# A change to a kernel

A Trainium2 kernel in Tile. Each change is traced through the code before it is run; then its result is given, and at the end why.

## The inputs

From the reference program:

~~~python
D_MODEL = 1024
BATCH = 1
SEQ = 1024
DEPTH = 1
CTX_LEN = 256
GRID_W = 64
EPS = 1e-6
ATT_HEADS = 8
ATT_KV_HEADS = 2
ATT_GROUP = ATT_HEADS // ATT_KV_HEADS
ATT_HEAD_DIM = 64
WINDOW = 128
ATT_BLOCK = 128
ROPE_BASE = 10000.0
ROPE_AXIS_DIM = ATT_HEAD_DIM // 2
ML_HEADS = 4
ML_V_DIM = 128
ML_QK_DIM = 64
ML_CHUNK = 64
ML_CONV = 3
ATT_WIDTH = ATT_HEADS * ATT_HEAD_DIM
ATT_KV_WIDTH = ATT_KV_HEADS * ATT_HEAD_DIM
ML_WIDTH = ML_HEADS * ML_V_DIM
ML_QK_WIDTH = ML_HEADS * ML_QK_DIM
ML_GATES = 4 * ML_HEADS
MIX_WIDTH = ATT_WIDTH + ML_WIDTH
FFN_HIDDEN = -(-8 * D_MODEL // (3 * 256)) * 256
COLS = (ATT_WIDTH, ATT_KV_WIDTH, ATT_KV_WIDTH, ML_QK_WIDTH, ML_QK_WIDTH, ML_WIDTH, ML_WIDTH, ML_GATES)
IN_WIDTH = sum(COLS)
SPLIT_AT = tuple(sum(COLS[:i + 1]) for i in range(len(COLS) - 1))
kernel_name = 'hymba_style_mlstm_swa_sandwich_adaln_block'
_drawn_inputs = setup_inputs
def setup_inputs(seed: int = 0) -> dict:
    key = jax.random.key(seed)
    ks = jax.random.split(key, 20)
    nrm = lambda k, shape, s: jax.random.normal(k, shape, jnp.float32) * s
    fgt = jnp.linspace(3.0, 6.0, ML_HEADS, dtype=jnp.float32)
    zh = jnp.zeros((ML_HEADS,), jnp.float32)
    gate_base = jnp.concatenate([zh, fgt, zh, fgt])
    return {
        'x': nrm(ks[0], (BATCH, SEQ, D_MODEL), 1.0),
        'c': nrm(ks[1], (BATCH, D_MODEL), 1.0),
        'ctx': nrm(ks[2], (BATCH, CTX_LEN, D_MODEL), 1.0),
        'c_ctx': nrm(ks[3], (D_MODEL,), 1.0),
        'w_ada': nrm(ks[4], (DEPTH, D_MODEL, 6 * D_MODEL), 0.5 * D_MODEL ** -0.5),
        'b_ada': nrm(ks[5], (DEPTH, 6 * D_MODEL), 0.02),
        'g_pre_mix': 1.0 + nrm(ks[6], (DEPTH, D_MODEL), 0.05),
        'w_in': nrm(ks[7], (DEPTH, D_MODEL, IN_WIDTH), D_MODEL ** -0.5),
        'w_conv_qk': nrm(ks[8], (DEPTH, ML_CONV, 2 * ML_QK_WIDTH), ML_CONV ** -0.5),
        'b_gates': gate_base[None, :] + nrm(ks[9], (DEPTH, ML_GATES), 0.1),
        'attn_sink': nrm(ks[10], (DEPTH, ATT_HEADS), 0.5),
        'g_mlstm_out': 1.0 + nrm(ks[11], (DEPTH, ML_WIDTH), 0.05),
        'w_out': nrm(ks[12], (DEPTH, MIX_WIDTH, D_MODEL), MIX_WIDTH ** -0.5),
        'g_post_mix': 1.0 + nrm(ks[13], (DEPTH, D_MODEL), 0.05),
        'g_pre_ffn': 1.0 + nrm(ks[14], (DEPTH, D_MODEL), 0.05),
        'w_ffn_in': nrm(ks[15], (DEPTH, D_MODEL, 2 * FFN_HIDDEN), D_MODEL ** -0.5),
        'w_ffn_out': nrm(ks[16], (DEPTH, FFN_HIDDEN, D_MODEL), FFN_HIDDEN ** -0.5),
        'g_post_ffn': 1.0 + nrm(ks[17], (DEPTH, D_MODEL), 0.05),
    }
def setup_inputs(seed=0):
    import zlib
    import numpy as np
    out = dict(_drawn_inputs(seed))
    spreads = {}
    factors = {'g_pre_mix': 2.849,
     'attn_sink': 64.0,
     'g_mlstm_out': 4.108,
     'g_post_mix': 3.656,
     'g_pre_ffn': 2.853,
     'g_post_ffn': 3.802}
    for name, (base, spread) in spreads.items():
        noise = np.random.default_rng([zlib.crc32(name.encode()), seed]).standard_normal(out[name].shape)
        drawn = base * np.exp(spread * noise) if base else spread * noise
        out[name] = __import__('jax').numpy.asarray(drawn.astype(out[name].dtype))
    for name, factor in factors.items():
        out[name] = (out[name] * factor).astype(out[name].dtype)
    return out
~~~

## The kernel

This version passes the check below. Parts that the changes do not touch are left out, as marked.

~~~python
from contextlib import ExitStack
import numpy as np
import concourse.bacc as bacc
import concourse.bass as bass
import concourse.tile as tile
from concourse import mybir
from concourse.bass_utils import run_bass_kernel_spmd
F32 = mybir.dt.float32
F32R = mybir.dt.float32r
AF = mybir.ActivationFunctionType
ALU = mybir.AluOpType
PSUM = bass.MemoryType.PSUM
ADD, SUB, MUL, MAX, MIN = ALU.add, ALU.subtract, ALU.mult, ALU.max, ALU.min
P = 128
D = 1024
KT = D // P
S = 1024
NT = S // P
L = 256
NC_ = L // P
# ... lines 21 to 23 left out
NEG = -1.0e30
PW = 642
TILES = ["mk0", "mk1", "ak", "mq0", "mq1", "aq0", "aq1", "aq2", "aq3", "mo0", "mo1", "mo2", "mo3"]
CUP, CLO, CSEL, CIND = 0, 128, 256, 384
NCONST = 448
VSIL, VCONV, VGML, VBADA, VGPM, VGPF = 0, 16, 28, 32, 64, 72
VID = 80
NVEC = VID + P
PLAN_ML = ("T0 A0 A1 A2 A3 T1 T2 T3 V0 N0 T4 z V1 w s N1 x p l", "T0 A0 A1 A2 A3 T1 T2 V0 N0 T3 M0 T4 z V1 w s M1 O N1 x p l")
PLAN = ("T0 A0 A1 A2 A3 T1 T2 T3 N0 T4 N1 z p l", "T0 A0 A1 A2 A3 T1 T2 T3 N0 M0 T4 N1 M1 O z p l")
PLAN13 = "T0 A0 A1 A2 A3 m T1 T2 P0 T3 N0 M0 T4 P1 N1 P2 M1 O P3 l"
NTS = 9
WR = ((1, 2), (4, 5), (6, 7), (0, 3), (14, 15), (10, 13), (12, 8), (9, 11))
# ... lines 37 to 43 stand in the diff
    dma = nc.sync.dma_start
    def open_pool(name, bufs=1, side="left", space=None):
        kw = dict(name=name, bufs=bufs, reuse_waits="tile")
        if space is not None:
            kw["space"] = space
        else:
            kw["side"] = side
# ... lines 51 to 54 left out
    def split(hi, lo, raw):
        act.copy(hi, raw)
        dve.tensor_tensor(lo, raw, hi.bitcast(F32), SUB)
    def load_split(hi, lo, src, raw):
        r = dma(raw, src)
        split(hi, lo, raw)
        return r
    def mm3(ps, a, b, first, last, more=False):
        kw = dict(skip_group_check=more)
        pe.matmul(ps, a[0], b[0], start=first, stop=False, **kw)
        pe.matmul(ps, a[0], b[1], start=False, stop=False, **kw)
        pe.matmul(ps, a[1], b[0], start=False, stop=last, **kw)
    def bcast(ap_row, n=P):
        return ap_row.broadcast_to([n, ap_row.shape[-1]])
    def hcast(t, n=4, w=P):
        return t.rearrange("p (h o) -> p h o", o=1).broadcast_to([t.shape[0], n, w])
    cp = open_pool("const")
    c = cp[1]
    cst = c.tile([P, NCONST], F32, name="cst")
    vec = c.tile([P, NVEC], F32, name="vec")
    bcr = c.tile([P, 24], F32, name="bcr")
    epst = c.tile([P, 1], F32, name="epst")
    one = c.tile([P, 1], F32, name="one")
    ones = c.tile([P, P], F32, name="ones")
    mF = c.tile([P, P], F32, name="mF")
# ... lines 80 to 87 stand in the diff
    dma(vec, vecs)
    pool.memset(epst, EPS)
    pool.memset(one, 1.0)
    pool.memset(ones, 1.0)
    ident = vec[:, VID:VID + P]
    up, lw = cst[:, CUP:CUP + P], cst[:, CLO:CLO + P]
    sel, ind = cst[:, CSEL:CSEL + P], cst[:, CIND:CIND + 64]
    act.activation(csil, vec[:, VSIL:VSIL + 16].rearrange("p (k t) -> p k t", t=2), AF.Silu)
    tc.keep_in_program_order(act.activation(st[:, 63:64], epst, AF.Sqrt))
    convw = vec[:, VCONV:VCONV + 12].rearrange("p (i t) -> p i t", t=3)
    def bcol(i):
        return vec[:, VBADA + 8 * i:VBADA + 8 * i + 8]
    gtm_d = tc.dram_tile([1, D], F32, name="gtm_d")
    rp = open_pool("R")
    def R(k, name, shape, dt=F32):
        t = rp[1].tile([P, 1152 if k < 4 else 1024], dt, name=name, tag=f"r{k}")
        n = int(np.prod(shape))
        v = t[:, 0:n]
        if len(shape) == 2:
            v = v.rearrange("p (a b) -> p a b", b=shape[1])
        elif len(shape) == 3:
            v = v.rearrange("p (a b c) -> p a b c", b=shape[1], c=shape[2])
        elif len(shape) == 4:
            v = v.rearrange("p (a b c d) -> p a b c d", b=shape[1], c=shape[2], d=shape[3])
        return v
    vp = open_pool("V")
    V = vp[1].tile([P, NT, 4, 129], F32, name="V")
    Vc = vp[1].tile([P, NC_, 4, 129], F32, name="Vc")
# ... lines 116 to 122 stand in the diff
    htp = open_pool("hT", side="right")
    hh = [htp[1].tile([P, 4, S], F32R, name=f"hh{i}") for i in range(2)]
    hl = [htp[1].tile([P, 4, S], F32R, name=f"hl{i}") for i in range(2)]
    ch, cl = [], []
    gp = open_pool("gcol")
    ucol = gp[1].tile([P, P], F32, name="ucol")
    emcol = gp[1].tile([P, P], F32, name="emcol")
# ... lines 130 to 132 left out
    w_d = tc.dram_tile([P, P], F32, name="w_d")
    p1 = open_pool("p1")
    q1 = p1[1]
    w1h = [q1.tile([P, 4, 384], F32R, name=f"w1h{i}")[:, :, 0:272] for i in range(2)]
    w1l = [q1.tile([P, 4, 384], F32R, name=f"w1l{i}")[:, :, 0:272] for i in range(2)]
    cz = q1.tile([P, KT, 32], F32, name="cz")
    pool.memset(cz, 0.0)
# ... lines 140 to 170 stand in the diff
            pts[i] = pa.tile([P, 4, P], F32, name="pt", tag="tp", bufs=2)[:, 0]
# ... lines 172 to 183 stand in the diff
        if i not in pts:
            prep_t(i)
        rw = hraw.pop(i)
        raw2[i] = [rw[:, 4 * b:4 * b + 4] for b in range(2)]
        if i >= XT:
            for k in range(KT):
                dve.scalar_tensor_tensor(rw[:, k], rw[:, k], scol[:, i // NT, k:k + 1], pts[i], MUL, MUL)
            return
        for b in range(2):
            dve.tensor_tensor(raw2[i][b], pts[i][b], hcast(scol[:, i // NT, 4 * b:4 * b + 4]), MUL)
    def prep_b(i):
        if i not in raw2:
            prep_m(i)
        q, j = (0, i) if i < NT else (1, i - NT)
# ... lines 198 to 309 stand in the diff
            sl = slice(i * P, (i + 1) * P)
            return hh[b][:, k, sl], hl[b][:, k, sl]
        sl = slice((i - NT) * P, (i - NT + 1) * P)
# ... lines 313 to 327 stand in the diff
        return ps
# ... lines 329 to 335 stand in the diff
                          bcr[:, 0:8].rearrange("p (k h) -> p k h", h=4), ADD)
        dve.tensor_tensor(G[:, 2:4, sb, :], ps[:, 8:16].rearrange("p (k h) -> p k h", h=4),
                          bcr[:, 8:16].rearrange("p (k h) -> p k h", h=4), ADD)
        act.copy(av[:, i], ps[:, 16:144].rearrange("p (g v) -> p g v", v=64))
# ... lines 340 to 346 stand in the diff
        for b in bs:
            for k in range(4):
# ... lines 349 to 391 stand in the diff
        rr = g0[0:1, 768:1024].rearrange("p (i d s h) -> p i d s h", i=2, d=2, h=4)
        v = [g1[:, 192 * i:192 * i + 192] for i in range(2)]
        mr = g1[0:1, 384:512].rearrange("p (d s h) -> p d s h", d=2, h=4)
        bl, m = g1[:, 512:514], g1[:, 514:518]
        for d in range(2):
            f = G[:, 2 * d + 1].rearrange("p s h -> p (s h)")
            dve.scalar_tensor_tensor(tm[:, d * 64:d * 64 + 64], f, -1.0, f, MUL, MIN)
        act.activation(tm, tm, AF.Exp)
        act.activation(tm, tm, AF.Ln, bias=one)
        for d in range(2):
            f = G[:, 2 * d + 1].rearrange("p s h -> p (s h)")
            dve.scalar_tensor_tensor(lf[:, d * 64:d * 64 + 64], f, 0.0, tm[:, d * 64:d * 64 + 64], MIN, SUB)
        pg = pa.tile([P, 2, P], F32, name="pg", tag="gx", bufs=2)
        for d in range(2):
            r = slice(d * 64, d * 64 + 64)
            pe.matmul(pg[r, 0, :], lf[:, r], lw if d else up, start=True, stop=True)
            pe.matmul(pg[r, 1, :], G[:, 2 * d].rearrange("p s h -> p (s h)"), ident, start=True, stop=True)
        dve.tensor_copy(b, pg[:, 0, :])
        dve.tensor_tensor(u, pg[:, 1, :], b, SUB)
        dve.tensor_tensor_scan(cm[0:64], u[0:64], u[0:64], NEG, MAX, MAX)
        for i in range(2):
            pool.memset(v[i][64:128, 128:192], NEG)
        src = v[0]
        dve.tensor_copy(src[64:128, 0:128], u[64:128])
        for k in range(7):
            sh = 1 << k
            dst = cm[64:128] if k == 6 else v[(k + 1) % 2][64:128, 0:128]
            dve.tensor_tensor(dst, src[64:128, 0:128], src[64:128, sh:128 + sh], MAX)
            src = v[(k + 1) % 2]
# ... lines 421 to 423 left out
        pr = pa.tile([1, 2, P], F32, name="pr", tag="gx", bufs=2)
        for i in range(2):
            pe.matmul(pr[0:1, i], bl[:, i:i + 1], ident, start=True, stop=True)
        pool.memset(mr, 0.0)
        dve.tensor_copy(rr.rearrange("p i d s h -> p i (d s h)"), pr)
        for d in range(2):
            for h in range(4):
                dve.tensor_tensor_scan(mr[:, d, 1:11, h], rr[:, 1, d, 0:10, h], rr[:, 0, d, 0:10, h], 0.0, MAX, ADD)
        pm = pa.tile([P, 1], F32, name="pm", tag="gx", bufs=2)
# ... lines 433 to 435 left out
        dve.scalar_tensor_tensor(c1, mc, bl[:, 1:2], bl[:, 0:1], MAX, ADD)
        dve.tensor_tensor(c1, bl[:, 0:1], c1, SUB)
        act.activation(dc, c1, AF.Exp, bias=mc)
        win, amb, uc, di = lf, v[1][:, 0:P], tm, v[0][:, 0:64]
        dve.tensor_scalar(aa, cm, mc, -1.0, MAX, MUL)
        dve.tensor_tensor(amb, aa, b, SUB)
        act.activation(win, aa, AF.Exp, bias=mc)
        dve.tensor_scalar(uc, u, c1, None, ADD)
        dma(a_d, aa)
        dma(w_d, win)
        pt = pa.tile([P, 3, P], F32, name="pgt", tag="gx", bufs=2)
        for i, t in enumerate((u, amb, uc)):
            pe.transpose(pt[:, i, :], t, ident)
        dve.tensor_copy(ucol, pt[:, 0])
        act.activation(emcol, pt[:, 1], AF.Exp)
        act.activation(wkcol, pt[:, 2], AF.Exp)
        dve.tensor_scalar(di, ind, dc, None, MUL)
        pd = pa.tile([P, 64], F32, name="pd", tag="gx", bufs=2)
# ... lines 454 to 460 left out
    def ml_weights(n):
        wt_ = R((6, 7, 8, 15, 5)[n % 5], f"w{n}", (2, 4, P))
        for d in range(2):
            s_, r0 = rows_of(n, d)
            w = wt_[:, d]
            dma(w, bcast(a_d[r0:r0 + 4, :].rearrange("(o h) t -> o (h t)", o=1)).rearrange("p (h t) -> p h t", h=4))
            for h in range(4):
                dve.scalar_tensor_tensor(w[:, h], w[:, h], ucol[:, r0 + h:r0 + h + 1], mB if d else mF, ADD, ADD)
# ... lines 469 to 471 left out
    def tload(j):
        wh = R(9 + j % 2, f"th{j}", (KT, P), F32R)
        wl = R(11 + j % 2, f"tl{j}", (KT, P), F32R)
        with tc.issue_after(xd[NI - 1].ins):
            twd[j] = load_split(wh, wl, wt[j], R(13 + j % 2, f"tw{j}", (KT, P)))
        tws[j] = wh, wl
    gates()
    for i in range(NFILL, NI):
        s2(i)
        if i in (NFILL + 1, NFILL + 2):
            tload(i - NFILL - 1)
        if i > NFILL:
            ml_weights(i - NFILL - 1)
    for n in range(NI - NFILL - 1, NT):
# ... lines 486 to 488 left out
    k2 = [akp[1].tile([P, S + L], F32R, name=f"k2_{g}") for g in range(2)]
# ... lines 490 to 493 left out
    mk = [R(4 + i, f"mk{i}", (S,)) for i in range(2)]
    mq = [R(6 + i, f"mq{i}", (S,)) for i in range(2)]
    mkc = R(8, "mkc", (4, L))
# ... lines 497 to 502 left out
    aq_d = [tc.dram_tile([8, 64, S], F32, name=f"aq_d{p}") for p in "hl"]
    def T(i, name):
        return q2.tile([P, S], F32, name=name, tag=f"s{i}")
    def tproj(j, with_ctx):
        wh, wl = tws.pop(j)
        ps = [pa.tile([P, 512], F32, name=f"t{j}_{i}", tag="mm", bufs=4) for i in range(2)]
        if with_ctx:
            ps.append(pa.tile([P, 4, P], F32, name=f"tc{j}", tag="tp", bufs=2).rearrange("p a b -> p (a b)"))
        for kt in range(KT):
            b, k = kt // 4, kt % 4
            f, l = kt == 0, kt == KT - 1
            mov = [(hh[b][:, k, i * 512:(i + 1) * 512], hl[b][:, k, i * 512:(i + 1) * 512]) for i in range(2)]
            if with_ctx:
                mov.append((ch[b][:, k, :], cl[b][:, k, :]))
            outs = [ps[0], ps[1]] + ([ps[2][:, :L]] if with_ctx else [])
            for o, m in zip(outs, mov):
                pe.matmul(o, wh[:, kt], m[0], start=f, stop=False)
                pe.matmul(o, wh[:, kt], m[1], start=False, stop=False)
            for o, m in zip(outs, mov):
                pe.matmul(o, wl[:, kt], m[0], start=False, stop=l)
        return ps
    def conv(ps, w, dsts, scale):
        for seg, d in enumerate(dsts):
            n = L if seg else S
# ... lines 527 to 529 left out
            if seg:
                act.copy(rw[:, 1:1 + L], ps[2][:, :L])
            else:
                for i in range(2):
                    act.copy(rw[:, 1 + i * 512:1 + (i + 1) * 512], ps[i])
            t = R(15, "ct", (S,))[:, :n]
            dve.tensor_scalar(t, rw[:, 0:n], w[:, 0:1], None, MUL)
            dve.scalar_tensor_tensor(t, rw[:, 1:n + 1], w[:, 1:2], t, MUL, ADD)
            dve.scalar_tensor_tensor(t, rw[:, 2:n + 2], w[:, 2:3], t, MUL, ADD)
            act.activation(d, t, AF.Silu)
            if scale != 1.0:
                pool.tensor_scalar(d, d, scale, 1.0, MUL, MUL)
    shuf = [(i + 16) % 32 for i in range(32)]
    def rope(ps, dst, scale):
        a = q2.tile([P, S + 2], F32, name="ra", tag="cr")
        b = R(15, "rb", (S,))
        for i in range(2):
            sl = slice(i * 512, (i + 1) * 512)
            act.activation(a[:, sl], ps[i], AF.Copy, scale=scale)
            dve.scalar_tensor_tensor(dst[:, sl], ps[i], scale, cost[:, sl], MUL, MUL)
        dve.stream_shuffle(b, a[:, 0:S], shuf)
        pool.tensor_tensor(b, b, sint, MUL)
        dve.tensor_tensor(dst, dst, b, ADD)
    acc = {}
    def ada_rest(sec, j):
        a = acc[sec] = T(2, f"acc{sec}")
        pool.memset(a, 0.0)
        with tc.issue_after(twd[j].ins):
            if sec == 2:
                dma(a[0:1, :], bada[:, sec * D:(sec + 1) * D])
            for kt in range(KT):
                t = T((1, 3, 4, 5, 6)[kt % 5], f"wb{sec}_{kt}")
                dma(t, wada[kt * P:(kt + 1) * P, sec * D:(sec + 1) * D])
                dve.scalar_tensor_tensor(a, t, csil[:, kt, 0:1], a, MUL, ADD)
    def ada_rest2(sec):
        a = acc[sec]
        if sec == 2:
            gr = T(1, "gr")[0:1]
            dma(gr, gqm)
            h, l, o = (q2.tile([P, S], F32R, name=f"acc{x_}", tag=f"s{n}") for x_, n in (("h", 3), ("l", 4), ("o", 5)))
            o = o[:, 0:2]
            act.copy(o, ones[:, 0:2])
            split(h, l, a)
            for i in range(2):
                sl = slice(i * 512, (i + 1) * 512)
                ps = pa.tile([2, 512], F32, name=f"ar{sec}{i}", tag="gx", bufs=2)
                pe.matmul(ps, o, h[:, sl], start=True, stop=False)
                pe.matmul(ps, o, l[:, sl], start=False, stop=True)
                dve.tensor_tensor(gr[:, sl], ps[0:1], gr[:, sl], MUL)
            dma(gtm_d, gr)
            return
        ps = pa.tile([P, KT], F32, name=f"ar{sec}", tag="gx", bufs=2)
        for kt in range(KT):
            pe.matmul(ps[:, kt:kt + 1], a[:, kt * P:(kt + 1) * P], one, start=True, stop=True)
# ... lines 584 to 626 left out
        qhl[i] = [qq.tile([P, 4, P], F32R, name=f"q{p}", tag=f"q{p}", bufs=3) for p in "hl"]
        for t, src in zip(qhl[i], aq_d):
            for d in range(2):
                qlast[0] = dma(t[64 * d:64 * d + 64].bitcast(F32), src[4 * g:4 * g + 4, :, n * P:(n + 1) * P].rearrange("h d t -> d h t")).ins
    def ml_queries(d, j, hf):
        t = qpp[1].tile([P, 4, P], F32, name=f"qb{d}{j}{hf}", tag="qb", bufs=3)
        for hb in range(2):
            r = d * 64 + 8 + 2 * j + hb + 16 * hf
            src = w_d[r:r + 13:4, :].rearrange("(o m) t -> o m t", o=1).broadcast_to([64, 4, P])
# ... lines 636 to 645 left out
    class Soft:
        def __init__(self, i):
            self.i = i
            self.n, self.g = items[i]
            self.pr = prs[i] = qpr.tile([P, 4, PW], F32, name="pr_", tag="pr", bufs=3)
# ... lines 651 to 653 left out
        def scores(self, h, early=False):
# ... lines 655 to 660 left out
            if early:
                s0, ps = 0, pa.tile([P, 512], F32, name="s", tag=("tp", "gx")[h % 2], bufs=2)
                parts = ps[:, 0:w - L], ps[:, w - L:w]
            else:
                ps = pb.tile([P, 1024], F32, name="s", tag="s", bufs=2)
                parts = ps[:, s0:512], ps[:, 512:512 + L]
# ... lines 667 to 684 left out
    def ml_load(n, parts=(0, 1, 2)):
# ... lines 686 to 707 left out
    for j, name in enumerate(TILES):
# ... lines 709 to 728 left out
        ps = tproj(j, name in ("mk0", "mk1", "ak"))
# ... lines 730 to 734 left out
        elif name == "ak":
# ... lines 736 to 740 left out
            for a, b, w, dst in ((kr, ks, S, slice(0, S)), (kc[:, 0:L], kc[:, L:2 * L], L, slice(S, S + L))):
# ... lines 742 to 744 left out
                for g in range(2):
                    act.copy(k2[g][0:64, dst], (b if g else a)[0:64])
                    lo = (a if g else b)[64:P]
# ... lines 748 to 807 left out
    psT[1].tile([P, 4, P], F32, name="pt", tag="pt", bufs=4)
    def bank():
        return psT[1].tile([P, 4, P], F32, name="pt", tag="pt", bufs=nbk[0])
# ... lines 811 to 827 left out
    def ml_values(n, d):
        wt_, qp_, hs = wts[n], qps[n], hss[n][0]
# ... lines 830 to 853 left out
    def ml_norm(n):
        hs = hss[n][0]
        sq = qa.tile([P, 4], F32, name="sq", tag="sq", bufs=2)
# ... lines 857 to 859 left out
        act.activation(sq, sq, AF.Ln, bias=epst, scale=1.0 / 128)
        act.activation(sq, sq, AF.Exp, scale=-0.5)
        pool.tensor_tensor(hs, hs, hcast(sq), MUL)
    def ml_out(n):
        hs, so = hss.pop(n)
        pt = bank()
# ... lines 866 to 868 left out
    wo_d = [tc.dram_tile([KT, P, D], F32, name=f"wo_d{p}") for p in "hl"]
    wraw = {}
    def wout_raw(i):
# ... lines 872 to 875 left out
        for k in [i] if i < 4 else [i + 1]:
            if k in WSPLIT:
                j = WSPLIT[k]
                wraw[j] = qa.tile([P, D], F32, name=f"wor{j}", tag=("wor", "woxh", "woxl")[max(k - 5, 0) % 3], bufs=1)
# ... lines 880 to 883 left out
    def wout_split(i):
        j = WSPLIT[i]
        raw = wraw.pop(j)
        if j in WTRIP:
            h, l = wraw[j] = [qa.tile([P, D], F32R, name=f"wox{p}{j}", tag=f"wox{p}", bufs=1) for p in "hl"]
# ... lines 889 to 897 left out
    class Values:
# ... lines 899 to 904 left out
        def tr(self, t):
            pt = bank()
# ... lines 907 to 914 left out
    def pv(a, b, ts, more, pin=True):
# ... lines 916 to 933 left out
        h, l = (qq.tile([P, 4, P], F32R, name=f"m{x_}{hf}", tag=f"q{x_}", bufs=3) for x_ in "hl")
        split(h, l, mix[n][:, 4 * hf:4 * hf + 4, :])
        mhl[n, hf] = h, l
    def omm(n, hf, ks):
        h, l = mhl[n, hf]
        first, last = (0, 7) if n == 0 else (4, 3)
        for k in ks:
            j = 4 * hf + k
            for i in range(2):
                sl = slice(i * 512, (i + 1) * 512)
# ... lines 944 to 1028 left out
    bh = {x: [h2p[1].tile([P, 4, 512], F32R, name=f"b{x}{p}", tag=f"b{x}{p}") for p in "hl"] for x in ("11", "21", "22")}
# ... lines 1030 to 1045 left out
        raws[p] = prp[1].tile([P, 2, KT, P], F32, name=f"wr{p}", tag="wr", bufs=2)
# ... lines 1047 to 1075 left out
    def opost1(n):
        ss, r1, _, _ = ocol(n)
# ... lines 1078 to 1082 left out
    def opost2(n):
        _, _, s2, r2 = ocol(n)
# ... lines 1085 to 1089 left out
    def otr(n):
        for b in range(2):
            pt = hx[n, b] = bank()
            for k in range(4):
                kk = 4 * b + k
                pe.transpose(pt[:, k, :], hx[n][:, kk * P:(kk + 1) * P], ident)
    def omod(n, both=False):
        for kk in range(KT):
            s_, b_ = sfc[:, kk:kk + 1], hfc[:, kk:kk + 1]
# ... lines 1099 to 1102 left out
    def bsplit(n, b):
        half, i = n // 4, n % 4
        o = bh[f"{b + 1}{half + 1}"]
        tok = slice(i * P, (i + 1) * P)
# ... lines 1107 to 1149 left out
    TSRC = {"T2": (8, 0, 0), "T1": (12, 4, 0), "T3": (0, 4, 4), "T4": (4, 0, 4)}
    def tsplit(x, kp, i0, i1, parts):
        slot, n0, k0 = TSRC[x]
        if (x, kp) not in th:
            th[x, kp] = [R(slot + 2 * kp + p, f"t{x}{p}{kp}", (2, 512), F32R) for p in range(2)]
        if (x, i0) == ("T1", 3):
            src = hx["T1"][:, 2 * kp:2 * kp + 2].rearrange("p k (i t) -> p k i t", i=1)
        else:
            src = mixt[:, n0 + i0:n0 + i1, k0 + 2 * kp:k0 + 2 * kp + 2, :].rearrange("p i k t -> p k i t")
        hi, lo = (o[:, :, i0 * P:i1 * P].rearrange("p k (i t) -> p k i t", t=P) for o in th[x, kp])
# ... lines 1160 to 1163 left out
    def tsp(x, i0, i1, parts="hl"):
# ... lines 1165 to 1238 left out
    def wop(p, x, parts="hl"):
        if x not in wops[p]:
            wops[p][x] = qw.tile([P, 2, 4, P], F32R, name=f"w{x}_{p}", tag=f"w{x}", bufs=2 if x == "22" else 1)
        w, raw = wops[p][x], wq4(p)[{"S3": 0, "S4": 1, "S1": 2, "S2": 3, "22": 3}[x]]
# ... lines 1243 to 1304 left out
    def aq4(j):
        a1, a2 = tm_[2 * j, "a"], tm_[2 * j + 1, "a"]
# ... lines 1307 to 1342 left out
    def gacc(k):
# ... lines 1344 to 1347 left out
        for i in range(2):
            sl = slice(i * 512, (i + 1) * 512)
# ... lines 1350 to 1356 left out
        h = gt["hl"] = gtp[1].tile([P, 2, D], F32R, name="ghl", tag="bt")
        split(h[:, 0], h[:, 1], gt["acc"])
    def gmul():
        for i in range(2):
            sl = slice(i * 512, (i + 1) * 512)
# ... lines 1362 to 1487 left out
    def fsrc(q):
        s_, j = q // NJ + 1, q % NJ
        lo, hi = slice(0, 512), slice(512, D)
# ... lines 1491 to 1527 left out
    for p in range(4, HT):
# ... lines 1529 to 1556 left out
        if p == HT - 2:
            gacc(KT)
# ... lines 1559 to 1601 left out
        elif not end:
# ... lines 1603 to 1608 left out
    sv, uv, vv, cv = ([t[:, i] for k in s_ for t in [R(k, f"{n}{k}", (2, 512))] for i in range(2)]
                      for n, s_ in (("s", (8, 9)), ("u", (10, 11)), ("v", (12, 13)), ("c", (14, 15))))
    xres, later = {}, []
    def fcol(n):
        return [st[:, 20 + 4 * n + i:21 + 4 * n + i] for i in range(3)]
    def half_done(n, c_, src, dst):
        if dst is not src:
            dve.tensor_tensor(dst, src, GTf[:, c_ * 512:(c_ + 1) * 512], MUL)
        act.activation(prp[1].tile([P, 512], F32, name="jk", tag="mh", bufs=2), src, AF.Square, accum_out=fcol(n)[c_])
        if dst is src:
            dve.tensor_tensor(dst, src, GTf[:, c_ * 512:(c_ + 1) * 512], MUL)
    def x1load(n):
        xres[n] = R(n, f"xr{n}", (2, 512))
        dma(xres[n].rearrange("p a b -> p (a b)"), x1_d[n * P:(n + 1) * P])
    def row_done(n, parts):
        s0, s1_, r = fcol(n)
        dve.tensor_tensor(r, s0, s1_, ADD)
        rms_r(r, r)
        row_out(n, parts)
    def row_out(n, parts):
        r = fcol(n)[2]
        for c_, t in enumerate(parts):
            dve.scalar_tensor_tensor(t, t, r, xres[n][:, c_], MUL, ADD)
            dma(out[n * P:(n + 1) * P, c_ * 512:(c_ + 1) * 512], t)
    def spost(s_, m):
        s, u, v = sv[m], uv[m], vv[m]
        if s_ == 1:
            act.copy(s, X4[m])
        elif s_ == 2:
            add(s, s, Y4[m])
            later.append(lambda: half_done(m, 0, s, s))
        elif s_ == 4:
            act.copy(u, X4[m])
        elif s_ == 5:
            act.copy(v, X4[m])
            add(v, v, Y4[m])
            later.append(lambda: half_done(4 + m, 1, v, v))
        elif s_ == 6:
            add(u, u, Y4[m])
            b_ = fcol(4 + m)[1]
            later.append(lambda: (half_done(m, 1, u, u), row_done(m, (s, u)),
                                  dve.tensor_scalar(b_, b_, 1.0 / D, EPS, MUL, ADD)))
        elif s_ == 7:
            s0, b_, r = fcol(4 + m)
            act.activation(prp[1].tile([P, 512], F32, name="jk", tag="mh", bufs=2), X4[m], AF.Square, accum_out=s0)
            act.activation(r, s0, AF.Sqrt, bias=b_, scale=1.0 / D)
            dve.tensor_tensor(cv[m], X4[m], GTf[:, 0:512], MUL)
            dve.reciprocal(r, r)
            row_out(4 + m, (cv[m], v))
    LA = 4
    for s_ in range(1, 8):
# ... lines 1660 to 1666 left out
        for j in range(NJ - KL):
# ... lines 1668 to 1686 left out
            if later:
                later.pop(0)()
# ... lines 1689 to 1704 left out
def _consts():
    f = np.float32
    c = np.zeros((P, NCONST), f)
    c[:, CUP:CUP + P] = np.triu(np.ones((P, P), f))
    c[:, CLO:CLO + P] = np.tril(np.ones((P, P), f))
    r = np.arange(P)
    head, slot, dr = r % 4, (r // 4) % 16, r // 64
    p = np.arange(P)
    c[:, CSEL:CSEL + P] = (head[:, None] % 2 == p[None, :] // 64)
    col = np.arange(64)
    cd, cs, cj = col // 32, (col // 2) % 16, col % 2
    c[:, CIND:CIND + 64] = ((dr[:, None] == cd) & (slot[:, None] == cs) & (head[:, None] // 2 == cj))
    tok = np.arange(S)
    inv = np.power(f(10000.0), -np.arange(16, dtype=f) / f(16)).astype(f)
    row, colp = (tok // 64).astype(f), (tok % 64).astype(f)
    cos, sin = np.zeros((P, S), f), np.zeros((P, S), f)
    for q in range(P):
        d = q % 64
        ang = ((row if d < 32 else colp) * inv[d % 16]).astype(f)
        cos[q] = np.cos(ang)
        sin[q] = np.sin(ang) * (-1 if d % 32 < 16 else 1)
    return c, cos, sin
def pack(i):
    a = {k: np.asarray(v) for k, v in i.items()}
    w = a["w_in"][0]
# ... lines 1730 to 1736 stand in the diff
        tiles[f"mo{j}"] = mow[:, 128 * j:128 * j + 128]
    for j in range(2):
        tiles[f"mq{j}"] = mqw[:, 128 * j:128 * j + 128]
        tiles[f"mk{j}"] = mkw[:, 128 * j:128 * j + 128]
    tiles["ak"] = akw
    def ttile(z):
        return z.reshape(KT, P, P).transpose(1, 0, 2)
    conv = a["w_conv_qk"][0]
    vec = np.concatenate(
        [np.stack([a["c"][0].reshape(KT, P), a["c_ctx"].reshape(KT, P)], 0).transpose(2, 1, 0).reshape(P, 16),
         conv.reshape(3, 4, P).transpose(2, 1, 0).reshape(P, 12),
         a["g_mlstm_out"][0].reshape(4, P).T]
        + [a["b_ada"][0].reshape(6, KT, P)[i].T for i in (0, 1, 3, 4)]
        + [a[k][0].reshape(KT, P).T for k in ("g_pre_mix", "g_pre_ffn")] + [np.eye(P, dtype=np.float32)], 1)
    wo = a["w_out"][0]
    wop = np.stack([np.concatenate([wo[64 * j:64 * j + 64], wo[256 + 64 * j:256 + 64 * j + 64]], 0) for j in range(4)]
                   + [wo[512 + 128 * j:640 + 128 * j] for j in range(4)], 0)
    fi = a["w_ffn_in"][0].reshape(KT, P, 2, HT, P).transpose(3, 2, 1, 0, 4)
    con, cos, sin = _consts()
    return {
        "x": cc(a["x"][0]), "ctx": cc(a["ctx"][0]), "vecs": cc(vec),
        "xtr": cc(np.concatenate([a["x"][0, 6 * P:], a["ctx"][0]], 0).reshape(4, P, KT, P).transpose(0, 3, 2, 1)),
# ... lines 1759 to 1765 stand in the diff
    }
def kernel(**inputs):
    ins = pack(inputs)
    nc = bacc.Bacc("TRN2", target_bir_lowering=False, num_devices=1, dynamic_dma_scratch_size=1024)
    args = {k: nc.dram_tensor(f"in_{k}", v.shape, mybir.dt.from_np(v.dtype), kind="ExternalInput").ap() for k, v in ins.items()}
    args["out"] = nc.dram_tensor("out_0", (S, D), F32, kind="ExternalOutput").ap()
    with tile.TileContext(nc, schedule_with_timeline_sim=True) as tc:
        body(tc, **args)
    r = run_bass_kernel_spmd(nc, [{f"in_{k}": v for k, v in ins.items()}], core_ids=[0])
    return np.asarray(r.results[0]["out_0"]).reshape(1, S, D)
~~~

## The check

Each version is built for the chip and then run in the instruction-level simulator with its race detector on. The run must end, and the outputs must be finite and agree with the reference within bounds. A version can fail by a data race, a semaphore race, a deadlock, NaN or inf, wrong values, a read of memory that it has not written, or a refusal by the build. The simulator fills memory that was never written with NaN and refuses most reads of bytes that still belong to an earlier tile. Tile gives a tile its slot at its first write; tiles of one tag take their slots in the order in which the code first writes them, while other ready work may be reordered; a deadlock over slots is found when the kernel is built. The race detector takes semaphore waits and drains, with what follows from them, as order. Queue order serves between TensorE's matmuls and transposes, except in the row-tile case below; on another engine it does not order a compute instruction's write after an earlier compute instruction's read, whatever the distance. It also counts as data races, when nothing orders them, two engines on one PSUM bank and 32-partition quadrant, reads included; two matmuls from different row tiles of one tiling mode into one bank and quadrant; and two Pool instructions in which different Q7 cores both read or both write the same 16 partitions, the cores being counted from each operand's start partition. A wait on an engine's compute instruction covers its earlier compute instructions. Most reads of SBUF or PSUM bytes last written under another tensor's name are refused, padding included.

## Change 1, to the kernel above

~~~diff
--- before.py
+++ after.py
@@ -37,7 +37,7 @@
 WTRIP = (3, 6, 7)
 WLOADS = {8: (3, 6), 9: (7,)}
 WSPLIT = {1: 3, 2: 6, 3: 7, 5: 0, 6: 4, 7: 1, 8: 2, 9: 5}
-def body(tc, x, ctx, xtr, vecs, bcv, bada, gqm, gqf, wada, ws1, ws2, wt, wout, wfi, wfo,
+def body(tc, x, ctx, xtr, vecs, bcv, bada, gqm, gqf, wada, wmod, wsq, wt, wout, wfi, wfo,
          const, cosc, sinc, out):
     nc = tc.nc
     pe, act, dve, pool = nc.tensor, nc.scalar, nc.vector, nc.gpsimd
@@ -80,8 +80,8 @@
     mB = c.tile([P, P], F32, name="mB")
     csil = c.tile([P, KT, 2], F32, name="csil")
     st = c.tile([P, 64], F32, name="st")
-    scol = c.tile([P, 2, KT], F32, name="scol")
-    hcol = c.tile([P, 2, KT], F32, name="hcol")
+    hs_ = c.tile([P, 2, 2, KT], F32, name="hs")
+    hcol, scol = hs_[:, 0], hs_[:, 1]
     sfc = c.tile([P, KT], F32, name="sfc")
     hfc = c.tile([P, KT], F32, name="hfc")
     c.tile([P, 32], F32, name="pad")
@@ -116,7 +116,6 @@
     vp[1].tile([P, 88], F32, name="padv")
     av = vp[1].tile([P, NT + NC_, 2, 64], F32, name="av")
     G = vp[1].tile([P, 4, 16, 4], F32, name="G")
-    pool.memset(V[:, :, :, 128:129], 1.0)
     pool.memset(G, 0.0)
     psA = open_pool("psA", space=PSUM)
     pa = psA[1]
@@ -140,31 +139,43 @@
     dve.tensor_copy(cz[:, :, 0:2], csil)
     def w2_tile(part, i, name):
         return q1.tile([P, 4 * 384], F32R, name=name, tag=f"w2{part}{i}")
-    xts, hraw, xd, w2d = {}, {}, {}, {}
+    xts, hraw, xd = {}, {}, {}
+    XT, ET, NQ_ = 6, 3, 4
+    pin = tc.keep_in_program_order
+    w2h = [w2_tile("h", b, f"w2h_{b}").rearrange("p (k n) -> p k n", k=4) for b in range(2)]
+    w2l = [w2_tile("l", b, f"w2l_{b}").rearrange("p (k n) -> p k n", k=4) for b in range(2)]
+    vf = V.rearrange("p n h v -> p (n h v)")
+    wraw = [vf[:, 1504 + 1312 * i:1504 + 1312 * (i + 1)] for i in range(2)]
+    rr = av.rearrange("p n g v -> p (n g v)")[:, 768:1280]
+    bb = st[:, 36:52].rearrange("p (s k) -> p s k", s=2)
     def rms_r(dst, ss):
         act.activation(dst, ss, AF.Sqrt, bias=epst, scale=1.0 / D)
         dve.reciprocal(dst, dst)
-    def prep_a2(i):
-        tc.keep_in_program_order(act.activation(xts[i], xts[i], AF.Copy, scale=st[:, 10 + i:11 + i]))
-    def prep_a(i, parts=(0, 1)):
+    last = None
+    def chain(f, *z):
+        nonlocal last
+        with tc.issue_after(last) if last is not None else ExitStack():
+            last = f(*z).ins
+    def prep_l(i):
         j = i - NT
         xt = xts[i] = R(4 + i % 4, f"xt{i}", (D,))
         xd[i] = dma(xt, x[i * P:(i + 1) * P] if i < NT else ctx[j * P:(j + 1) * P])
-        hraw[i] = R((2, 3)[i] if i < 2 else (12, 13, 8, 9, 10, 11)[i % 6], f"hraw{i}", (KT, P))
-        if i >= XT:
-            with tc.issue_after(w2d[min(i - XT, 1)]):
-                dma(hraw[i], xtr[i - XT])
-        sq = act.activation(xt if i >= XT else hraw[i].rearrange("p a b -> p (a b)"), xt, AF.Square, accum_out=st[:, i:i + 1])
-        if i > 1:
-            tc.keep_in_program_order(sq)
-        if 1 not in parts:
-            tc.keep_in_program_order(act.activation(st[:, 10 + i:11 + i], st[:, i:i + 1], AF.Sqrt, bias=epst, scale=1.0 / D))
-            return
-        rms_r(st[:, 10 + i:11 + i], st[:, i:i + 1])
+        hraw[i] = R((0, 1, 2, 3, 10, 11, 12, 13, 8, 9)[i], f"hraw{i}", (KT, P))
+        return xd[i]
+    def prep_c(i):
+        xt, r = xts[i], st[:, 10 + i:11 + i]
+        q = act.activation(xt if i >= XT else hraw[i].rearrange("p a b -> p (a b)"), xt, AF.Square, accum_out=st[:, i:i + 1])
+        if i:
+            pin(q)
+        pin(act.activation(r, st[:, i:i + 1], AF.Sqrt, bias=epst, scale=1.0 / D))
+        q = dve.reciprocal(r, r)
+        if i <= ET:
+            pin(q)
         if i < XT:
-            pool.tensor_scalar(xt, xt, st[:, 10 + i:11 + i], 1.0, MUL, MUL)
+            q = pool.tensor_scalar(xt, xt, r, 1.0, MUL, MUL)
+            if i <= ET:
+                pin(q)
     pts = {}
-    XT = 6
     def prep_t(i, keep=False, parts=(0, 1)):
         xt = xts[i]
         if i >= XT:
@@ -172,12 +183,12 @@
             pe.matmul(pts[i], st[:, 10 + i:11 + i].broadcast_to([P, P]), ident, start=True, stop=True)
             return
         for b in parts:
-            pt = pa.tile([P, 4, P], F32, name="pt", tag="tp" if i else "mm", bufs=2 if i else 4)
+            pt = pa.tile([P, 4, P], F32, name="pt", tag="tp", bufs=2)
             for k in range(4):
                 kk = 4 * b + k
                 t = pe.transpose(pt[:, k, :], xt[:, kk * P:(kk + 1) * P], ident)
-                if keep and (not kk or i == 1):
-                    tc.keep_in_program_order(t)
+                if keep:
+                    pin(t)
             pts.setdefault(i, []).append(pt)
     raw2 = {}
     def prep_m(i):
@@ -198,112 +209,190 @@
         hs, ls = (hh, hl) if i < NT else (ch, cl)
         tok = slice(j * P, (j + 1) * P)
         raws_ = raw2.pop(i)
-        for b in (1, 0) if i == 0 else range(2):
-            r = (dve if i < 2 else pool).tensor_tensor(raws_[b], raws_[b], hcast(hcol[:, q, 4 * b:4 * b + 4]), ADD)
-            if i < 2:
-                tc.keep_in_program_order(r)
+        for b in range(2):
+            pool.tensor_tensor(raws_[b], raws_[b], hcast(hcol[:, q, 4 * b:4 * b + 4]), ADD)
         for b in range(2):
             h_ = hs[b][:, :, tok]
-            if i + b == 0:
-                for k in range(4):
-                    tc.keep_in_program_order(act.activation(h_[:, k], pts[i][b][:, k], AF.Identity,
-                                                            scale=scol[:, q, k:k + 1], bias=hcol[:, q, k:k + 1]))
-            else:
-                tc.keep_in_program_order(act.copy(h_, raws_[b]))
-            if i + b == 1 and i == 0:
-                w1_split(1, (-1,))
-                w1_split(1, (0,))
-                w1_split(1, (1,))
-            r = dve.tensor_tensor(ls[b][:, :, tok], raws_[b], h_.bitcast(F32), SUB)
-            if i == 0:
-                tc.keep_in_program_order(r)
-        if i == 0:
-            with tc.issue_after(last):
-                prep_a(2, (0,))
-            r2 = st[:, 12:13]
-            tc.keep_in_program_order(dve.reciprocal(r2, r2))
-            prep_a2(2)
-    def slab_load(hi, lo, src, n, k0):
-        for k in (0, 2):
-            load_split(hi[:, k:k + 2], lo[:, k:k + 2], src[:, k:k + 2], R((14, 15)[k // 2], f"wr{n}_{k0}{k}", (2, n)))
-    w1r = {}
-    def w1_load(i):
-        w1r[i] = R(i, f"wr1_{i}", (4, 272))
-        return dma(w1r[i], ws1[:, i]).ins
-    def w1_split(i, part=None):
-        if part is None or -1 in part:
-            for k in (0, 2):
-                r = act.copy(w1h[i][:, k:k + 2], w1r[i][:, k:k + 2])
-                if part:
-                    tc.keep_in_program_order(r)
-        for k in (0, 1) if part is None else part if part[0] >= 0 else ():
-            sl = slice(2 * k, 2 * k + 2)
-            r = dve.tensor_tensor(w1l[i][:, sl], w1r[i][:, sl], w1h[i][:, sl].bitcast(F32), SUB)
-            if part:
-                tc.keep_in_program_order(r)
-    last = None
-    pcols = {1: pa.tile([P, 4, P], F32, name="pcol", tag="gx", bufs=2)}
-    wm = pa.tile([P, 4, P], F32, name="warm", tag="gx", bufs=2)
-    for i in range(11):
-        pe.matmul(wm[:, i % 4], ones, ones, start=True, stop=True)
+            pin(act.copy(h_, raws_[b]))
+            dve.tensor_tensor(ls[b][:, :, tok], raws_[b], h_.bitcast(F32), SUB)
+    wm = pa.tile([P, 4, P], F32, name="warm", tag="mm", bufs=4)
     def warm(n):
         for i in range(n):
-            tc.keep_in_program_order(pe.matmul(wm[0:32, i % 4], cz[:, 0, :], ones, start=True, stop=True))
-    for sec in (1, 0):
-        pr = pa.tile([P, 512], F32, name=f"pr{sec}", tag="mm", bufs=4)
-        for kt in range(KT):
-            w = R(8 + kt, f"wa{sec}_{kt}", (D,))
-            with tc.issue_after(last) if last is not None else ExitStack():
-                last = dma(w, wada[kt * P:(kt + 1) * P, sec * D:(sec + 1) * D]).ins
-            for i in range(2):
-                g = 32 * (2 * (kt % 2) + i)
-                tc.keep_in_program_order(pe.matmul(pr[g:g + 32], cz[:, kt, :], w[:, i * 512:(i + 1) * 512],
-                                                   start=kt < 2, stop=kt > 5))
-            if kt < KT - 1:
-                warm(1)
-            if (sec, kt) == (0, 1):
-                for i in range(2):
-                    with tc.issue_after(last):
-                        prep_a(i)
-                        last = xd[i].ins
-            if (sec, kt) == (0, 2):
-                prep_t(0, True)
-                prep_m(0)
-                with tc.issue_after(last):
-                    last = w1_load(0)
-                w1_split(0)
-            if (sec, kt) == (0, 4):
-                prep_t(1, True)
-                prep_m(1)
-        rr = Vc.rearrange("p n h v -> p (n h v)")[:, 512 * sec:512 * sec + 512]
-        if sec == 0:
-            with tc.issue_after(last):
-                last = w1_load(1)
-            with tc.issue_after(last):
-                last = dma(bcr, bcast(bcv)).ins
-            pcols[0] = pa.tile([P, 4, P], F32, name="pcol", tag="gx", bufs=2)
-            warm(2)
-        for e, sl in ((act.copy, slice(0, 256)), (dve.tensor_copy, slice(256, 512))):
-            tc.keep_in_program_order(e(rr[:, sl], pr[:, sl]))
+            pin(pe.matmul(wm[:, i % 4], ones, ones, start=True, stop=True))
+    was, prs_ = {}, {}
+    def wm_load(q, p):
+        was[q, p] = R(8 + 4 * (q % 2) + p, f"wm{q}{p}", (2, 512))
+        return dma(was[q, p].rearrange("p t c -> p (t c)"), wmod[q, p])
+    def wq_load(q):
+        return dma(wraw[q % 2], wsq[q])
+    def ld(t):
+        for z in t.split():
+            if z[0] == "x":
+                chain(prep_l, int(z[1:]))
+            elif z[0] == "m":
+                chain(wm_load, int(z[1]), int(z[2]))
+            else:
+                chain(wq_load, int(z[1]))
+    def pr_mm(q, h):
+        if not h:
+            prs_[q] = pa.tile([P, 512], F32, name=f"pr{q}", tag="gx" if q < 3 else "tp", bufs=2)
+        for t in range(4):
+            pin(pe.matmul(prs_[q][32 * t:32 * t + 32], cz[:, 4 * h + t, :], was[q, 2 * h + t // 2][:, t % 2],
+                          start=not h, stop=h == 1))
+    def mod_row(q):
+        pin(act.copy(rr[:, 0:256], prs_[q][:, 0:256]))
+        pin(dve.tensor_copy(rr[:, 256:512], prs_[q][:, 256:512]))
+    pcl = {}
+    def mod_t(q):
+        pcl[q] = pa.tile([P, 4, P], F32, name=f"pcol{q}", tag="gx" if q < 2 else "tp", bufs=2)
         for k in range(4):
-            tc.keep_in_program_order(pe.transpose(pcols[sec][:, k, :], rr[:, k * P:(k + 1) * P], ident))
-        if sec == 0:
-            warm(3)
-        pcv = pcols[sec].rearrange("p k (g c) -> p g k c", c=32)
-        for q in range(2):
-            t = (hcol, scol)[sec][:, q].rearrange("p (i k) -> p i k", k=4)
-            b_ = bcol(sec).rearrange("p (i k) -> p i k", k=4)
-            if sec:
-                dve.scalar_tensor_tensor(t, pcv[:, 0:2, :, q], 1.0, b_, ADD, ADD)
-                dve.tensor_tensor(t, pcv[:, 2:4, :, q], t, ADD)
-                t = scol[:, q]
-                dve.tensor_tensor(t, t, vec[:, VGPM:VGPM + 8], MUL)
-            else:
-                tc.keep_in_program_order(dve.tensor_tensor(t, pcv[:, 0:2, :, q], b_, ADD))
-                tc.keep_in_program_order(dve.tensor_tensor(t, pcv[:, 2:4, :, q], t, ADD))
-    pool.memset(Vc[:, :, :, 128:129], 1.0)
-    ch += [R(i, f"ch{i}", (4, L), F32R) for i in range(2)]
-    cl += [R(2 + i, f"cl{i}", (4, L), F32R) for i in range(2)]
+            pin(pe.transpose(pcl[q][:, k, :], rr[:, k * P:(k + 1) * P], ident))
+    def mod_col(q):
+        f = slice(2 * q, 2 * q + 2)
+        pv_ = pcl.pop(q).rearrange("p (s b) (g c) -> p g s c b", s=2, c=32)
+        o = hs_[:, :, :, f]
+        t = bb[:, :, f].rearrange("p s (o k) -> p s o k", o=1).broadcast_to([P, 2, 2, 2])
+        for g in range(4):
+            pin(dve.tensor_tensor(o, pv_[:, g, :, 0:2], t, ADD))
+            t = o
+        pin(dve.tensor_tensor(scol[:, :, f], scol[:, :, f],
+                              vec[:, VGPM + 2 * q:VGPM + 2 * q + 2].rearrange("p (o k) -> p o k", o=1).broadcast_to([P, 2, 2]), MUL))
+    def w_(q):
+        b, k = q // 2, 2 * (q % 2)
+        w = wraw[q % 2]
+        return ((w1h[b][:, k:k + 2], w1l[b][:, k:k + 2], w[:, 0:544].rearrange("p (k n) -> p k n", k=2)),
+                (w2h[b][:, k:k + 2], w2l[b][:, k:k + 2], w[:, 544:1312].rearrange("p (k n) -> p k n", k=2)))
+    def w_hi(q):
+        for h_, l_, w in w_(q):
+            pin(act.copy(h_, w))
+    def w_lo(q, i):
+        h_, l_, w = w_(q)[i]
+        pin(dve.tensor_tensor(l_, w, h_.bitcast(F32), SUB))
+    def t_cp(i, b, e):
+        o = hraw[i][:, 4 * b:4 * b + 4]
+        pin(act.copy(o, pts[i][b]) if e is act else dve.tensor_copy(o, pts[i][b]))
+    def hpart(t, i, q):
+        return t[q // 2][:, 2 * (q % 2):2 * (q % 2) + 2, i * P:(i + 1) * P]
+    def h_ts(i, q):
+        for k in (2 * q, 2 * q + 1):
+            pin(dve.tensor_scalar(hraw[i][:, k], hraw[i][:, k], scol[:, 0, k:k + 1], hcol[:, 0, k:k + 1], MUL, ADD))
+    def h_hi(i, q):
+        pin(act.copy(hpart(hh, i, q), hraw[i][:, 2 * q:2 * q + 2]))
+    def h_lo(i, q):
+        pin(dve.tensor_tensor(hpart(hl, i, q), hraw[i][:, 2 * q:2 * q + 2], hpart(hh, i, q).bitcast(F32), SUB))
+    sps = {}
+    def sq(i, q, mid=None):
+        if not q:
+            sps[i] = [pa.tile([P, 512], F32, name=f"slab{i}{j}", tag="mm" if i < 2 else "gx", bufs=4 if i < 2 else 2)[:, :n]
+                      for j, n in ((0, 272), (1, 384))]
+        b, k0 = q // 2, 2 * (q % 2)
+        (a1, l1), (a2, l2) = ((w1h[b], w1l[b]), (w2h[b], w2l[b]))
+        A, B = sps[i]
+        n = 0
+        for w, o, lo_, f, e in ((a1, A, 0, 1, 0), (a2, B, 0, 1, 0), (l1, A, 0, 0, 0), (a1, A, 1, 0, 1), (a2, B, 1, 0, 0), (l2, B, 0, 0, 1)):
+            for k in (k0, k0 + 1):
+                h_ = (hl if lo_ else hh)[b][:, k, i * P:(i + 1) * P]
+                pin(pe.matmul(o, h_, w[:, k], start=bool(f) and not q and k == k0, stop=bool(e) and q == 3 and k > k0))
+                n += 1
+                if mid and n == 6:
+                    mid()
+    dve.tensor_copy(bb[:, 0], bcol(0))
+    dve.tensor_scalar(bb[:, 1], bcol(1), 1.0, None, ADD)
+    ld("x0 m00 m01 m02 m03 w0 x1 m10 m11 m12 m13 w1 x2")
+    warm(20)
+    prep_c(0)
+    pr_mm(0, 0)
+    prep_t(0, True)
+    t_cp(0, 0, act)
+    t_cp(0, 1, dve)
+    warm(3)
+    pr_mm(0, 1)
+    ld("m20 m21 m22 m23")
+    mod_row(0)
+    warm(2)
+    mod_t(0)
+    w_hi(0)
+    mod_col(0)
+    warm(6)
+    h_ts(0, 0)
+    h_hi(0, 0)
+    w_lo(0, 0)
+    h_lo(0, 0)
+    w_lo(0, 1)
+    ld("w2")
+    sq(0, 0)
+    prep_c(1)
+    pr_mm(1, 0)
+    warm(1)
+    prep_t(1, True)
+    t_cp(1, 0, act)
+    h_ts(1, 0)
+    h_hi(1, 0)
+    t_cp(1, 1, dve)
+    h_lo(1, 0)
+    warm(3)
+    pr_mm(1, 1)
+    ld("m30 m31 m32")
+    mod_row(1)
+    sq(1, 0, lambda: mod_t(1))
+    w_hi(1)
+    mod_col(1)
+    h_ts(0, 1)
+    h_hi(0, 1)
+    w_lo(1, 0)
+    h_lo(0, 1)
+    w_lo(1, 1)
+    ld("w3 m33 x3 x4")
+    sq(0, 1)
+    prep_c(2)
+    h_ts(1, 1)
+    h_hi(1, 1)
+    h_lo(1, 1)
+    pr_mm(2, 0)
+    sq(1, 1)
+    prep_t(2, True)
+    t_cp(2, 0, act)
+    h_ts(2, 0)
+    h_hi(2, 0)
+    pr_mm(2, 1)
+    mod_row(2)
+    h_ts(2, 1)
+    h_hi(2, 1)
+    t_cp(2, 1, act)
+    h_lo(2, 0)
+    h_lo(2, 1)
+    sq(2, 0, lambda: mod_t(2))
+    w_hi(2)
+    mod_col(2)
+    h_ts(0, 2)
+    h_hi(0, 2)
+    w_lo(2, 0)
+    h_lo(0, 2)
+    w_lo(2, 1)
+    sq(2, 1)
+    h_ts(1, 2)
+    h_hi(1, 2)
+    h_lo(1, 2)
+    pr_mm(3, 0)
+    h_ts(2, 2)
+    h_hi(2, 2)
+    h_lo(2, 2)
+    sq(0, 2)
+    w_hi(3)
+    w_lo(3, 0)
+    w_lo(3, 1)
+    pool.memset(V[:, :, :, 128:129], 1.0)
+    pr_mm(3, 1)
+    mod_row(3)
+    sq(1, 2, lambda: mod_t(3))
+    mod_col(3)
+    prep_c(3)
+    for i in range(ET):
+        h_ts(i, 3)
+        h_hi(i, 3)
+        h_lo(i, 3)
+    sq(2, 2)
+    prep_t(3, True)
     def hop(i, kt):
         b, k = kt // 4, kt % 4
         if i < NT:
@@ -313,15 +402,6 @@
         return ch[b][:, k, sl], cl[b][:, k, sl]
     def slab(i, n, wh, wl):
         ps = pa.tile([P, 512], F32, name="slab", tag="mm", bufs=4)
-        if i == 0 and n == 272:
-            for kt in range(KT):
-                b, k = kt // 4, kt % 4
-                for w in (wh, wl):
-                    pe.matmul(ps[:, :n], hop(i, kt)[0], w[b][:, k], start=kt == 0 and w is wh, stop=False)
-            for kt in range(KT):
-                b, k = kt // 4, kt % 4
-                pe.matmul(ps[:, :n], hop(i, kt)[1], wh[b][:, k], start=False, stop=kt == KT - 1)
-            return ps
         for kt in range(KT):
             b, k = kt // 4, kt % 4
             mm3(ps[:, :n], hop(i, kt), (wh[b][:, k], wl[b][:, k]), kt == 0, kt == KT - 1)
@@ -329,7 +409,8 @@
     def vrow(i):
         return V[:, i] if i < NT else Vc[:, i - NT]
     def s1(i):
-        ps = slab(i, 272, w1h, w1l)
+        s1_out(i, slab(i, 272, w1h, w1l))
+    def s1_out(i, ps):
         sf = i + 2 if i < NT else i - NT
         sb = 9 - i if i < NT else 1 - (i - NT)
         dve.tensor_tensor(G[:, 0:2, sf, :], ps[:, 0:8].rearrange("p (k h) -> p k h", h=4),
@@ -340,7 +421,7 @@
         act.copy(vrow(i)[:, 0, 0:128], ps[:, 144:272])
     NI = NT + NC_
     NFILL = 3
-    w2h, w2l, s2ps = [], [], {}
+    s2ps = {}
     def s2(i, bs=(0, 1)):
         if 0 in bs:
             s2ps[i] = pa.tile([P, 512], F32, name="slab", tag="mm", bufs=4)
@@ -349,43 +430,30 @@
                 mm3(s2ps[i][:, :384], hop(i, 4 * b + k), (w2h[b][:, k], w2l[b][:, k]), 4 * b + k == 0, 4 * b + k == 7)
         if 1 in bs:
             act.copy(vrow(i)[:, 1:4, 0:128], s2ps.pop(i)[:, 0:384].rearrange("p (h v) -> p h v", v=128))
-    prep_b(0)
-    prep_b(1)
-    with tc.issue_after(xd[2].ins):
-        prep_a(3, (0,))
-    with tc.issue_after(xd[3].ins):
-        dma(cst, const)
-    for i in range(NI):
-        if i + 4 < NI and i < 2:
-            prep_a(i + 4)
-        if i == 0:
-            s1(i)
-            prep_t(2, True)
-        if i + 2 < NI:
-            prep_b(i + 2)
-        if i == 0:
-            r = st[:, 13:14]
-            dve.reciprocal(r, r)
-            tc.keep_in_program_order(pool.tensor_scalar(xts[3], xts[3], r, 1.0, MUL, MUL))
-        if i:
-            s1(i)
+    chain(lambda: dma(bcr, bcast(bcv)))
+    for i in range(ET):
+        sq(i, 3)
+        s1_out(i, sps[i][0])
+        act.copy(vrow(i)[:, 1:4, 0:128], sps[i][1].rearrange("p (h v) -> p h v", v=128))
+        if not i:
+            prep_c(4)
+            prep_b(3)
+    chain(prep_l, 5)
+    chain(lambda: dma(cst, const))
+    prep_c(5)
+    ch += [R(i, f"ch{i}", (4, L), F32R) for i in range(2)]
+    cl += [R(2 + i, f"cl{i}", (4, L), F32R) for i in range(2)]
+    for i in range(ET, NI):
+        if i + 3 < NI:
+            chain(prep_l, i + 3)
+            chain(lambda: dma(hraw[i + 3], xtr[i + 3 - XT]))
+            prep_c(i + 3)
+        if i + 1 < NI:
+            prep_b(i + 1)
+        s1(i)
         if i == 4:
             for m_, c_ in ((mF, up), (mB, lw)):
-                tc.keep_in_program_order(dve.tensor_scalar(m_, c_, -1.0, -NEG, ADD, MUL))
-        if i in (1, 2):
-            b = i - 1
-            w2h.append(w2_tile("h", b, f"w2h_{b}").rearrange("p (k n) -> p k n", k=4))
-            w2l.append(w2_tile("l", b, f"w2l_{b}").rearrange("p (k n) -> p k n", k=4))
-            with tc.issue_after(xd[5].ins):
-                for k in (0, 2):
-                    raw = R(14 + k // 2, f"wr384_{k}", (2, 384))
-                    w2d[b] = dma(raw, ws2[:, b, k:k + 2]).ins
-                    tc.keep_in_program_order(act.copy(w2h[b][:, k:k + 2], raw))
-                    dve.tensor_tensor(w2l[b][:, k:k + 2], raw, w2h[b][:, k:k + 2].bitcast(F32), SUB)
-        if 2 <= i < NI - 4:
-            prep_a(i + 4)
-        if 3 <= i < 3 + 2 * NFILL:
-            s2((i - 3) // 2, ((i - 3) % 2,))
+                pin(dve.tensor_scalar(m_, c_, -1.0, -NEG, ADD, MUL))
     def gates():
         g0, g1 = R(4, "g0", (D,)), R(5, "g1", (D,))
         tm, lf, b, u, cm, aa = (g0[:, P * i:P * i + P] for i in range(6))
@@ -1730,7 +1798,7 @@
     aqw, akw, avw, mqw, mkw, mvw, mow, mgw = np.split(w, np.cumsum([512, 128, 128, 256, 256, 512, 512]), axis=1)
     cc = np.ascontiguousarray
     def slab(z):
-        return cc(z.reshape(2, 4, P, -1).transpose(2, 0, 1, 3))
+        return z.reshape(4, 2, P, -1).transpose(0, 2, 1, 3).reshape(4, P, -1)
     tiles = {}
     for j in range(4):
         tiles[f"aq{j}"] = np.concatenate([aqw[:, 64 * j:64 * j + 64], aqw[:, 256 + 64 * j:256 + 64 * j + 64]], 1)
@@ -1759,7 +1827,8 @@
         "bcv": np.concatenate([a["b_gates"][0], a["attn_sink"][0]])[None, :],
         "bada": cc(a["b_ada"]), "gqm": cc(a["g_post_mix"]), "gqf": cc(a["g_post_ffn"]),
         "wada": cc(a["w_ada"][0]),
-        "ws1": slab(np.concatenate([mgw, avw, mvw[:, :128]], 1)), "ws2": slab(mvw[:, 128:]),
+        "wmod": cc(a["w_ada"][0][:, :2 * D].reshape(4, 2, P, 2, 4, 256).transpose(4, 0, 2, 1, 3, 5).reshape(4, 4, P, D)),
+        "wsq": cc(np.concatenate([slab(np.concatenate([mgw, avw, mvw[:, :128]], 1)), slab(mvw[:, 128:])], 2)),
         "wt": cc(np.stack([ttile(tiles[n]) for n in TILES], 0)),
         "wout": cc(wop), "wfi": cc(fi), "wfo": cc(a["w_ffn_out"][0].reshape(HT, P, D)),
         "const": con, "cosc": cos, "sinc": sin,
~~~

### Trace

1. Hunks in order.
- Signature and pack: `ws1, ws2` become `wmod, wsq`, with matching dictionary keys.
- Const pool: `scol`/`hcol` become views of `hs_` [P,2,2,8].
- V hunk: the early `pool.memset(V[:, :, :, 128:129], 1.0)` goes.
- Preparation hunk: adds `w2h/w2l`, `wraw` over V, `rr` over av, `bb` in st, and `prep_l`/`prep_c`. `hraw` gets new R slots, and pt 0 moves from tag mm to tp.
- Modulation hunk: `pr_mm`, `mod_row`, `mod_t`, `mod_col`, `h_ts/h_hi/h_lo`, `sq` and a hand schedule replace the old section loops. PSUM tags mm(4), gx(2), tp(2). The block with `pool.memset(Vc[:, :, :, 128:129], 1.0)` goes; a V memset is placed mid-schedule.
- Slab and main loop: `s1_out` is split out; tiles 0 to 2 take their results from `sps`; loads are chained; `ch`/`cl` move later.

2. Does the weight layout agree? In `wmod`, row = 256p+128t+r, so kt=2p+t, and a row of D holds t·512+s·256+c. `pr_mm` uses `cz[:, 4 * h + t, :]` with `was[q, 2 * h + t // 2][:, t % 2]`. For h=1, t=3 that is kt 7 and part 3, t 1: equal. In `wsq`, 2·272+2·384=1312 matches the slices 0:544 and 544:1312. These close.

3. `mod_col`: PSUM block k = 2s+b, viewed "p g s c b". `pv_[:, g, :, 0:2]` is [P,s,c,b] and `o` is [P,s,cond,2]. Four quadrant sums are added to `bb`, whose s=1 half already holds +1; scale columns 2q..2q+1 are then multiplied by the same columns of g_pre_mix. One PSUM operand per instruction. The index order is right.

4. gx slots, by first write: pr0, pcol0, pr1, pcol1, pr2, slab20, slab21. pr1 needs pr0, released by `mod_row(0)`. pcol1 needs pcol0, released by `mod_col(0)`. pr2 needs pr1, released by `mod_row(1)`. slab20 needs pcol1, released by `mod_col(1)`; slab21 needs pr2, released by `mod_row(2)`. All precede in code, so no cycle.

5. tp: pt0a/b, pt1a/b, pt2a/b, pcol2, pr3, pcol3, pt3a/b. The pairs of tiles 0 to 2 are emptied by `t_cp`. pcol3 follows `mod_col(2)`; pt3a/b follow `mod_row(3)` and `mod_col(3)`. mm: wm plus slab00, 01, 10, 11 is five tiles for four slots. The last warm write is `warm(3)` before `pr_mm(1,1)`, ahead of `sq(1,0)`, so slab11 can take that slot.

6. Could `mod_row` collide, ACT and DVE reading one bank? Tile serializes two engines on one bank within a tensor. `pr_mm` writes four column tiles into separate quadrants, and the PSUM page of the Trainium skill scopes the clear to bank × written quadrants, so each start spares the others. `sq` starts A and B once each, in separate banks.

7. R slots. was q0 is r8–11 and q1 r12–15; m20 reuses r8 after `pr_mm(0,1)`, m30 reuses r12 after `pr_mm(1,1)`. hraw4 (r10) is first written by Square in `prep_c(4)`, after `pr_mm(2,1)`. hraw6 (r12) is loaded after `pr_mm(3,0)`. xt4 (r4) follows `prep_t(0)`; xt8 (r4) follows `prep_b(4)` in trip i=3. ch/cl (r0–3) are first written in `prep_b(8)`, after hraw0–3 are spent. No reversed slot wait.

8. h pieces: tiles 0 to 2 each get quarters 0 to 3 of ts, hi and lo, the last in the loop over `range(ET)`. `t_cp` fills both halves before quarters 2 and 3. Each quarter of w hi/lo precedes its first `sq`.

9. `rr` is av elements 768..1279, rows 6 to 9 (10·128=1280). Rows 0 to 5 are not touched, and rows 6+ are written after `mod_t(3)`; same tensor name, so the dependency is tracked.

10. `wraw` spans V 1504..4127 (8·4·129=4128), starting inside row 2. Its last readers are `w_lo(2,1)` and `w_lo(3,1)`; then `pool.memset(V[:, :, :, 128:129], 1.0)`, then `vrow(2)` onward. The late V memset restores column 128 of V for all rows. This one is sound.

11. What stands in for the removed Vc memset? Vc is [P,2,4,129]. The old code used it as scratch for `rr` (elements 0..1023 of 1032), then wrote column 128 with ones. In the new text Vc is written only through `vrow(i)`: `act.copy(vrow(i)[:, 0, 0:128], ...)` and `vrow(i)[:, 1:4, 0:128]` for i=8, 9. Element 128 of each head has no writer in the printed lines. The V memset does not reach it, since Vc is a separate tile.

12. Could a left-out line have written it? One before the old schedule would have been overwritten by the old `rr` over Vc. The three lines beside `emcol` lie before that point. A later duplicate of a memset the passing code already had would be redundant, but the left-out lines cannot be inspected.

13. Is column 128 read? The reading lines are left out. The 129th column set to one beside 128 value columns is the normalizer's sum, and V and Vc share the width and the fill. The context rows feed the starting mLSTM state: `gates` gives slots 0 and 1 to them through `sb = 1 - (i - NT)`. So the state matmul over context chunks would take all 129 columns of Vc, including bytes nobody wrote.

14. Effect: the V pool is opened early, above const and R, and no earlier tile is shown in those bytes. They hold the simulator's fill, NaN; if the read were let through, a matmul might carry it into the normalizer state and every output token. The remaining hunks (bcr and cst loads chained ahead of their readers, mF/mB at i==4 after cst) are in order.

15. Weighing: slots, layouts, bank sharing and reuse of V and av close. The single open fault is the lost fill of Vc's ones column, independent of schedule. It would be met at the first read of Vc's 129th column, as a read of never-written memory. The forecast is a failure of that kind; the residual doubt is whether it would be reported as the read or as the NaN.

Verdict before the run: it reads memory that it has not written, or goes out of bounds (chance of passing: 7 in 100).

### Result

The version read memory that it had not written, or went out of bounds.

~~~text
RuntimeError: Attempt to read data for sbuf tensor Vc_88 (id: 20) accessed memory that's partially uninitialized
~~~

## Trying a fix

Step 11 found this fault: the message's `Vc_88 (id: 20)` is the tile `Vc`, and its "partially uninitialized" bytes fit element 128 of each head. The repair supplies that fill beside the `G` memset, since `Vc` is no longer scratch and its column waits for nothing.

~~~diff
--- before.py
+++ after.py
@@ -118,4 +118,5 @@
     G = vp[1].tile([P, 4, 16, 4], F32, name="G")
     pool.memset(G, 0.0)
+    pool.memset(Vc[:, :, :, 128:129], 1.0)
     psA = open_pool("psA", space=PSUM)
     pa = psA[1]
~~~

The fill covers 2 context rows times 4 heads, and `vrow(8)` and `vrow(9)` write elements 0 to 127, so all 129 elements per head are written. No tile, slot or PSUM bank is added, and later copies touch other columns. The first run stopped at this read, so a race or wrong values behind it remain possible; the traced layouts and slot orders make a pass likelier. Chance of passing: 80 in 100.

The patched version passed the check.

The run confirms that the message is gone and that no second fault stopped this version; it was not run on a chip. The patch cures the fault: the early fill survives because the later copies into `Vc` that are printed end at element 127. It gives up no part of the change. By the printed lines, a fill beside the `V` memset should also do, since `Vc` is untouched until `vrow(8)`.

## Why change 1 failed

The rule that never-written bytes may as a rule not be read comes from the check's text, and the message applies it. Before the change, the deleted memset protected the column: it ran after the old `rr` had finished with the tile.

A chip would likely be harmed too (not run): no line printed in the failing version sets that column, so the reader would take whatever SBUF held in place of 1.0.

The trace in hindsight. The forecast was right. Step 11 decided it, and its counts hold: old `rr` used elements 0 to 1023 of 1032.

Two details are wrong, and neither bears on the verdict. Step 12 says an early fill would have been overwritten by the old `rr`, but `rr` stopped at element 1023, so element 1031, the last of the column's eight, would have kept it. Step 13 gives `gates` the line `sb = 1 - (i - NT)`; the slots are set by `sf` and `sb` in `s1_out`, and `gates` only reads `G`.

Step 12 could not inspect the left-out lines, and the result settles that no unseen write filled the whole column before the read. Step 13 inferred the reader from the column's shape and fill; the message confirms a read of `Vc` but not which instruction made it. Step 14's spread of NaN to "every output token" is a guess that the run never reached. The patched version passing shows that the slots, layouts and banks of this version raise no fault in the check; it does not test each argument of the trace.

To carry over. When a change moves scratch out of a tile and deletes the block that used it, list every write the tile still gets and compare the list with the bytes that are still read. A constant column set in the deleted block must be set elsewhere if it is still read and nothing else writes it.
